# A change to a kernel

A Trainium2 kernel in raw Bass. Each change is traced through the code before it is run; then its result is given, and at the end why.

## The inputs

From the reference program:

~~~python
D_MODEL = 1024
BATCH = 1
SEQ = 256
DEPTH = 1
CHUNK = 64
Q_BLOCK = 128
SB_HEADS = 8
SB_HEAD_DIM = 64
SB_WIDTH = SB_HEADS * SB_HEAD_DIM
RW_HEADS = 8
RW_HEAD_DIM = 64
RW_WIDTH = RW_HEADS * RW_HEAD_DIM
W_LORA = 64
A_LORA = 64
G_LORA = 128
GN_EPS = RW_HEAD_DIM * 1e-5
N_BRANCH = 2
SB_COLS = 3 * SB_WIDTH
RW_COLS = 3 * RW_WIDTH + W_LORA + A_LORA + G_LORA
GATE_COLS = N_BRANCH * D_MODEL
IN_COLS = SB_COLS + RW_COLS + GATE_COLS
D_FF = ((8 * D_MODEL + 3 * 256 - 1) // (3 * 256)) * 256
RMS_EPS = 1e-6
MEM_LEN = 256
ATT_WIDTH = D_MODEL // 2
HEAD_DIM = 64
N_ATT_HEADS = ATT_WIDTH // HEAD_DIM
CONV_WIDTH = D_MODEL - ATT_WIDTH
CONV_K = 3
DILATED_PATTERNS = ((128, 1), (512, 4), (2048, 16))
N_MEM_HEADS = 4
MEM_HEAD_DIM = D_MODEL // N_MEM_HEADS
D_FF_2 = 4 * D_MODEL
NORM_EPS = 1e-6
NEG_INF = -1e30
IN_COLS_2 = 3 * ATT_WIDTH + 3 * CONV_WIDTH
_drawn_inputs = setup_inputs
def setup_inputs(seed=0):
    out = dict(first_inputs(seed))
    for name, value in second_inputs(seed + 1).items():
        if name != "x":
            out[name + "_2"] = value
    return out
def setup_inputs(seed=0):
    import zlib
    import numpy as np
    out = dict(_drawn_inputs(seed))
    spreads = {}
    factors = {'lnx_b': 4.558,
     'g_mix_2': 6.088,
     'g_attn_out_2': 8.0,
     'g_conv_out_2': 8.0,
     'g_xattn_2': 8.0,
     'g_mem_2': 8.0,
     'g_mlp_2': 7.439,
     'g_final_2': 2.725}
    for name, (base, spread) in spreads.items():
        noise = np.random.default_rng([zlib.crc32(name.encode()), seed]).standard_normal(out[name].shape)
        drawn = base * np.exp(spread * noise) if base else spread * noise
        out[name] = __import__('jax').numpy.asarray(drawn.astype(out[name].dtype))
    for name, factor in factors.items():
        out[name] = (out[name] * factor).astype(out[name].dtype)
    return out
~~~

## The kernel

This version passes the check below. Parts that the changes do not touch are left out, as marked.

~~~python
import concourse.bass as bass
from concourse import mybir
from contextlib import ExitStack
import numpy as np
P = 128
SEQ = 256
NT = SEQ // P
D = 1024
KD = D // P
HW = 512
NPAIR = HW // P
HD = 64
# ... lines 13 to 21 left out
RING = 3
UNIT = 2048
# ... lines 24 to 33 left out
def shape_constants():
# ... lines 35 to 50 left out
    for m in (1, 2, 4, 8, 16, 32):
        two = (i // (2 * m)) == (j // (2 * m))
        put(f"level{m}", (two & (i % (2 * m) < m) & (j % (2 * m) >= m)) * 1.0, "f16")
# ... lines 54 to 63 left out
    put("spread", (i == np.arange(HW)[None, :] // HD) * 1.0)
# ... lines 65 to 67 left out
def block_kernel(nc, A, out, dbg=None):
# ... lines 69 to 76 left out
    with ctx:
# ... lines 78 to 80 left out
        def sem(name):
            if name not in sems:
                sems[name] = ctx.enter_context(nc.semaphore(name))
            return sems[name]
        raw = [at(f"raw{i}", 8 * i, [P, UNIT]) for i in range(RING)]
        whi = [at(f"whi{i}", 24 + 16 * i, [P, UNIT], f32r) for i in range(RING)]
        wlo = [at(f"wlo{i}", 32 + 16 * i, [P, UNIT], f32r) for i in range(RING)]
# ... lines 88 to 91 left out
        XR = 85
        xres = at("xres", XR, [P, NT, D])
        A0 = 93
        xh = at("xh", A0, [P, KD, SEQ], f32r)
        xl = at("xl", A0 + 8, [P, KD, SEQ], f32r)
# ... lines 97 to 123 left out
        TT = at("TT", W + 58, [P, NH, P])
# ... lines 125 to 148 left out
        mh = at("mh", A0, [P, KD, SEQ], f32r)
        ml = at("ml", A0 + 8, [P, KD, SEQ], f32r)
# ... lines 151 to 156 left out
        dg = {n: dg_ for n in ("n1", "n2", "n3", "n4", "n5")}
        dg["mem"] = at("dg_mem", W + 25, [P, NT, P])
        one = at("one", 79.25, [P, P])
        rs1 = at("rs1", XR + 6.5, [P, SEQ])
# ... lines 161 to 172 left out
        m2h = at("m2h", W + 28, [P, KD, SEQ], f32r)
        m2l = at("m2l", W + 36, [P, KD, SEQ], f32r)
# ... lines 175 to 177 left out
        km = at("km", W + 59, [P, KD, SEQ])
        crs = at("crs", W + 67, [P, SEQ])
        memh = at("memh", W + 71, [P, KD, SEQ], f32r)
        meml = at("meml", W + 79, [P, KD, SEQ], f32r)
        mem = at("mem", W + 87, [P, NT, D])
        vm = at("vm", W + 87, [P, NT, D])
        qm = at("qm", W, [P, KD, SEQ])
        mp = [at(f"mp{i}", W + 8 + 4 * i, [P, NT, SEQ]) for i in range(2)]
        mq = [at(f"mq{i}", W + 10 + 4 * i, [P, NT, SEQ]) for i in range(2)]
        omh = at("omh", W + 16, [P, KD, SEQ], f32r)
        oml = at("oml", W + 24, [P, KD, SEQ], f32r)
        ORDER = ["n1", "mem", "p1", "n2", "p2", "n3", "att", "n4", "n5", "fin"]
        HALVES = ("p1", "p2", "fin")
        TURNED = ("n1", "mem", "n2", "n3", "att", "n4", "n5")
        LATER = ("n1", "mem", "n2", "n3", "n4", "n5")
# ... lines 193 to 199 left out
        for n in ("T", "hi", "xT"):
            EVENTS[n] = {n: NPAIR if n == "att" else KD for n in TURNED}
        def norm_sem(st, what):
            return sem("norm_" + what)
        def nth(st, what, n):
            return sum(EVENTS[what].get(o, 0) for o in ORDER[:ORDER.index(st)]) + n
        PS = ctx.enter_context(nc.psum_tensor("PS", [P, 8 * 512], f32))
# ... lines 207 to 220 left out
        NORM = {n: 2 + 6 * i for i, n in enumerate(["n1", "p1", "n2", "p2", "n3", "mem", "att", "n4", "n5", "fin"])}
# ... lines 222 to 236 left out
        U_RW = [cols_unit(w_in, RW0 + c) for c in (1536, 512, 768, 0, 256, 1024, 1280)]
# ... lines 238 to 263 left out
        for i in range(FF2_CHUNKS + 1):
            if i < FF2_CHUNKS:
                U_M["u", i] = cols_unit(A["w_up_2"], 256 * i)
            if i:
                U_M["d", i - 1] = rows_unit(A["w_down_2"], 2 * (i - 1), 2)
        NU = len(units)
        PART_O, PART_F, PART_VM, PART_O2, PART_OM, PART_M = 1, 4, 8, 11, 14, 17
        FILL2 = U_CV + U_KM[2:]
        raw_loaded = [sem(f"raw_loaded{i}") for i in range(RING)]
        FF_BODY, FF_TURNS = 2, (FF_CHUNKS - 3) // 2
        FF2_BODY, FF2_TURNS = 6, (FF2_CHUNKS - 4) // 6
# ... lines 275 to 280 stand in the diff
            for t in range(NT):
                sp.dma_start(xres[:, t, :], A["x"][0, t * P:(t + 1) * P, :]).then_inc(sem(f"x_loaded{t}"), 16)
            def load(u, n=0, step=0, shift=0):
                s = u % RING
# ... lines 285 to 292 stand in the diff
                sp.dma_start(raw[s][:].rearrange("p (k n) -> p k n", n=width), src).then_inc(raw_loaded[s], 16)
            for u in range(FF_FIRST):
                load(u)
                if u == RING:
                    sp.dma_start(lora[0:HD, :], A["w_up"][0]).then_inc(sem("lora_loaded"), 16)
                    sp.dma_start(lora[HD:P, :], A["a_up"][0]).then_inc(sem("lora_loaded"), 16)
                    sp.dma_start(gup[:], A["g_up"][0]).then_inc(sem("lora_loaded"), 16)
                    sp.dma_start(cst[:, P:], A["consts"][:, P:]).then_inc(sem("cst_loaded"), 16)
                    sp.dma_start(msk[:], A["masks"]).then_inc(sem("msk_loaded"), 16)
                if u == U_O[1]:
                    sp.wait_ge(sem("rwo"), NT)
                    sp.dma_start(mem[:], A["mem_2"][0].rearrange("(t p) n -> p t n", p=P)).then_inc(sem("mem_loaded"), 16)
                    sp.dma_start(xres[:], A["x"][0].rearrange("(t p) n -> p t n", p=P)).then_inc(sem("x_loaded0"), 16)
                    sp.dma_start(gmix[:], A["norm_mix_post"].rearrange("a n -> (a n)").partition_broadcast(P)).then_inc(sem("gmix_loaded"), 16)
                    sp.dma_start(gffn[:], A["norm_ffn_post"].rearrange("a n -> (a n)").partition_broadcast(P)).then_inc(sem("gffn_loaded"), 16)
                    sp.dma_start(gfin[:], A["g_final_2"].partition_broadcast(P)).then_inc(sem("gfin_loaded"), 16)
            with sp.Fori(0, FF_TURNS) as n:
# ... lines 310 to 313 left out
            with sp.Fori(0, FF2_TURNS) as n:
                for k in range(FF2_STEP):
                    load(FF2_FIRST + k, n, FF2_STEP, 256 * FF2_BODY)
            for u in range(FF2_FIRST + FF2_TURNS * FF2_STEP, NU):
                load(u)
            for i in range(2 * NT):
                sp.wait_ge(sem("result"), i + 1)
                cs_ = slice(512 * (i % 2), 512 * (i % 2) + 512)
                sp.dma_start(out[0, i // 2 * P:(i // 2 + 1) * P, cs_], xn[:, i // 2, cs_]).then_inc(sem("stored"), 16)
            sp.wait_ge(sem("stored"), 16 * 2 * NT)
        @block.tensor
        def _(pe):
            def mm(o, l, r, start, stop, **kw):
                return nc.tensor.matmul(o, l, r, start=start, stop=stop, **kw)
# ... lines 328 to 350 stand in the diff
                        last = mm(o, wl[:, k, fs], hi[:, k, :], False, k == kt - 1)
                    if between and f == 1:
                        between()
                last.then_inc(sem("units_used"), 1)
            def by_token(u, hi, lo, k0, b, first, end, later=0):
                n = units[u][1]
                kt = UNIT // n
                wh, wl = split(u, n, later)
                nc_ = n // 512
                if end:
                    steps = [(k, t, c) for t in range(NT) for c in range(nc_) for k in range(kt)]
                else:
                    steps = [(k, t, c) for k in range(kt) for t in range(NT) for c in range(nc_)]
                for k, t, c in steps:
                    ts = slice(t * P, (t + 1) * P)
                    o = bank(b[t * nc_ + c] if isinstance(b, tuple) else b + t * nc_ + c)
                    ns = slice(c * 512, (c + 1) * 512)
                    mm(o, hi[:, k0 + k, ts], wh[:, k, ns], first and k == 0, False)
                    mm(o, hi[:, k0 + k, ts], wl[:, k, ns], False, False)
                    last = mm(o, lo[:, k0 + k, ts], wh[:, k, ns], False, end and k == kt - 1)
                    if end and k == kt - 1 and (t, c) != (NT - 1, nc_ - 1):
                        last.then_inc(sem("part_done"), 1)
                last.then_inc(sem("units_used"), 1)
            def transpose_scaled(st, src, nf, b):
                for t in range(NT):
                    pe.wait_ge(norm_sem(st, "dg"), nth(st, "dg", t + 1))
                    for f in range(nf):
                        last = mm(PS[:, b * 512 + f * SEQ + t * P:b * 512 + f * SEQ + (t + 1) * P],
                                  src[:, t, f * P:(f + 1) * P], dg[st][:, t, :], True, True)
                        if t == NT - 1:
                            last.then_inc(norm_sem(st, "T"), 1)
            def transpose_in(st, src, b, ready, filler=0):
                for t in range(NT):
                    for f in range(KD):
                        if f % 4 == 0:
                            ready(t, f // 4)
                        if filler and t == 0 and f == 6:
                            pe.wait_ge(sem("km_evac"), filler)
                        last = nc.tensor.transpose(PS[:, b * 512 + f * SEQ + t * P:b * 512 + f * SEQ + (t + 1) * P],
                                                   src[:, t, f * P:(f + 1) * P], C("ident"))
                        if t == NT - 1:
                            last.then_inc(norm_sem(st, "T"), 1)
            def residual_in(st, b, filler=0):
                transpose_in(st, xres, b, lambda t, c: pe.wait_ge(norm_sem(st, "x"), nth(st, "x", 2 * t + c + 1)), filler)
            def scale_row(st, b):
                pe.wait_ge(norm_sem(st, "dg"), nth(st, "dg", 1))
                sts = ("mem", "n2") if st == "n2" else (st,)
                for n, s_ in enumerate(sts):
# ... lines 399 to 412 stand in the diff
                    pe.wait_ge(sem("lora_loaded"), 48)
                    for j in range(NPAIR):
                        mm(PS[:, 4 * 512 + j * SEQ:4 * 512 + (j + 1) * SEQ], lora[0:HD, j * P:(j + 1) * P],
                           rw[0:HD, 12, :], True, True)
                    for j in range(NPAIR):
                        last = mm(PS[:, 6 * 512 + j * SEQ:6 * 512 + (j + 1) * SEQ], lora[HD:P, j * P:(j + 1) * P],
                                  rw[HD:P, 12, :], True, True)
                    last.then_inc(sem("lora_out"), 1)
                if i == 4:
                    pe.wait_ge(sem("kk_sq"), 1)
                    pe.wait_ge(sem("lora_evac"), 1)
# ... lines 424 to 428 left out
            for i, u in enumerate(U_QK):
                pe.wait_ge(sem("out_evac"), i + 6)
                by_feature(u, xh, xl, (i + 7) % 2)
                if i == 0:
                    pe.wait_ge(sem("kk_rs"), 1)
                    for j in range(NPAIR):
                        last = mm(PS[:, 4 * 512 + j * SEQ:4 * 512 + (j + 1) * SEQ], C("spread")[0:NH, j * P:(j + 1) * P], krs[:],
                                  True, True)
                    last.then_inc(sem("kk_spread"), 1)
            for i, u in enumerate(U_V):
                by_token(u, xh, xl, 4 * i, 2, i == 0, i == 1)
# ... lines 440 to 447 left out
            def tokens(tt, qs):
                ts = slice(tt * P, (tt + 1) * P)
                for q in qs:
                    src = (eX, kk, eN, rw)[q]
                    for j in range(NPAIR):
                        s = src[:, 8 + j, ts] if q == 3 else src[:, j, ts]
                        last = nc.tensor.transpose(PS[:, (4 + q) * 512 + j * P:(4 + q) * 512 + (j + 1) * P], s, C("ident"))
                    last.then_inc(sem("tok_T"), 1)
            def pairs(tt, qs):
                ts = slice(tt * P, (tt + 1) * P)
                for q in qs:
                    l, r = ((kk, eX), (eN, eX), (kk, eP), (eN, eP))[q]
                    for g in range(2):
                        b = 2 * q + g
                        if tt == 0 and b < 2:
                            pe.wait_ge(sem("out_evac"), 19 - b)
# ... lines 464 to 469 left out
                        p = slice(HD * g, HD * g + HD)
# ... lines 471 to 488 left out
            def y_spread(tt):
                pe.wait_ge(sem("y_rs"), tt + 1)
                for j in range(NPAIR):
                    last = mm(PS[:, 6 * 512 + j * P:6 * 512 + (j + 1) * P], C("spread")[0:NH, j * P:(j + 1) * P],
# ... lines 493 to 495 left out
            for i in range(NH + 1):
                r = slice(HD * (i % 2), HD * (i % 2) + HD)
                b = 4 + i % 2
                if i < NH:
                    if i == 0:
                        pe.wait_ge(sem("out_evac"), 11)
                    if i >= 2:
                        pe.wait_ge(sem("sb_arg_read"), i - 1)
                    mm(PS[:, b * 512:b * 512 + SEQ], sk[r, i // 2, 0:P], sq[r, i // 2, :], True, False, skip_group_check=True)
                    mm(PS[:, b * 512 + SEQ:b * 512 + 384], sk[r, i // 2, P:SEQ], sq[r, i // 2, P:SEQ], False, True, skip_group_check=True) \
                        .then_inc(sem("sb_z"), 1)
                    pe.wait_ge(sem("out_evac"), i + 10)
                    by_feature(U_G[i], xh, xl, (i + 11) % 2)
                    pe.wait_ge(sem("sb_lf"), i + 1)
                    mm(PS[:, b * 512:b * 512 + 384], C("tri"), st2[i % 2][:], False, False, skip_group_check=True)
                    mm(PS[:, b * 512 + P:b * 512 + SEQ], C("ones"), st2[i % 2][:, SEQ:384], False, True,
                       skip_group_check=True).then_inc(sem("sb_arg"), 1)
# ... lines 513 to 517 left out
                if i >= 1:
# ... lines 519 to 524 left out
                    mm(o, sv[:, 0, h * HD:(h + 1) * HD], st4[h % 2][:, 0:SEQ], True, False, skip_group_check=True)
                    mm(o[:, P:SEQ], sv[:, 1, h * HD:(h + 1) * HD], st4[h % 2][:, SEQ:384], False, True,
                       skip_group_check=True).then_inc(sem("sb_o"), 1)
            for tt in range(NT):
# ... lines 529 to 576 left out
                for h in range(NH):
                    p = slice(HD * (h % 2), HD * (h % 2) + HD)
                    last = mm(PS[p, 6 * 512 + (h // 2) * P:6 * 512 + (h // 2 + 1) * P], at_[:, h * HD:(h + 1) * HD], TT[:, slot(h), :],
                              True, True, skip_group_check=True)
# ... lines 581 to 586 left out
                def y_values(heads):
                    for h in heads:
                        mm(PS[HD * (h % 2):HD * (h % 2) + HD, 3 * 512 + (h // 2) * P:3 * 512 + (h // 2 + 1) * P],
                           vt_[:, h * HD:(h + 1) * HD], RK[:, slot(h), :], False, False, skip_group_check=True)
                for c in range(2):
                    g = 2 * tt + c
                    rs_ = slice(CHUNK * c, CHUNK * c + CHUNK)
                    for j in range(NPAIR):
                        pe.wait_ge(sem("state"), 1 + NPAIR * (g - 1) + j + 1 if g else 1)
                        last = mm(PS[rs_, 512 + j * P:512 + (j + 1) * P], WT[:, j, rs_], St[:, g, j, :], True, True,
                                  skip_group_check=True)
                    last.then_inc(sem("u_mm"), 1)
                    if c == 0:
                        for j in range(NPAIR):
                            mm(PS[:, 3 * 512 + j * P:3 * 512 + j * P + CHUNK], St[:, g, j, :], eP[:, j, g * CHUNK:(g + 1) * CHUNK],
                               j == 0, False, skip_group_check=True)
                        y_values(range(2))
                    else:
                        for j in range(NPAIR):
                            mm(PS[:, 3 * 512 + j * P + CHUNK:3 * 512 + (j + 1) * P], St[:, g, j, :],
                               eP[:, j, g * CHUNK:(g + 1) * CHUNK], False, False, skip_group_check=True)
                    pe.wait_ge(sem("u_ready"), g + 1)
                    if g < 3:
                        for j in range(NPAIR):
                            o = PS[:, 2 * 512 + j * P:2 * 512 + (j + 1) * P]
                            js = slice(j * P, (j + 1) * P)
# ... lines 613 to 617 left out
                for h in range(NH):
                    last = mm(PS[HD * (h % 2):HD * (h % 2) + HD, 3 * 512 + (h // 2) * P:3 * 512 + (h // 2 + 1) * P],
                              Uc[:, h * HD:(h + 1) * HD], RB[:, slot(h), :], False, h == NH - 1, skip_group_check=True)
                last.then_inc(sem("y_mm"), 1)
            y_sum(1)
            by_feature(U_SO[0], sboh, sbol, 0, None, lambda: y_squares(1))
            y_spread(1)
            by_feature(U_SO[1], sboh, sbol, 2)
            pe.wait_ge(sem("rwo"), NT)
            for i in range(2):
                pe.wait_ge(sem("merge_a"), i + 1)
                by_feature(U_RO[i], rwoh, rwol, 2 * i)
# ... lines 630 to 635 left out
            pe.wait_ge(norm_sem("mem", "xT"), nth("mem", "xT", KD))
            by_feature(U_KM[0], memh, meml, 3)
# ... lines 638 to 657 left out
            by_feature(U_KM[1], memh, meml, 3)
            residual_in("n3", 0, 2)
            for i, u in enumerate(U_QK2):
                if i >= 2:
                    pe.wait_ge(sem("out2_evac"), i - 1)
                by_feature(u, xh, xl, i % 2, None if i else "n3")
                if i == 0:
                    scale_row("n3", 4)
            for i, u in enumerate(U_V2):
                by_token(u, xh, xl, 4 * i, 2, i == 0, i == 1)
# ... lines 668 to 677 left out
            def head_out(h):
                pe.wait_ge(sem("d_q"), h + 1)
                hs = slice(h * HD, (h + 1) * HD)
# ... lines 681 to 683 left out
            for i in range(NH):
                r = slice(HD * (i % 2), HD * (i % 2) + HD)
# ... lines 686 to 693 left out
                if i < 6:
                    by_feature(FILL2[i], xh, xl, i % 2)
                else:
                    by_feature(FILL2[i], memh, meml, i % 2)
# ... lines 698 to 716 left out
            for i, u in enumerate(U_O2):
                if i < 2:
                    pe.wait_ge(norm_sem("att", "xT"), nth("att", "xT", NPAIR))
# ... lines 720 to 727 left out
            for i in range(2):
                by_feature(U_QM[i], xh, xl, i, None if i else "n4")
# ... lines 730 to 759 left out
            by_feature(U_QM[2], xh, xl, 0)
# ... lines 761 to 763 left out
            by_feature(U_QM[3], xh, xl, 1)
# ... lines 765 to 773 left out
            def mlp(i, n=0):
                later = FF2_STEP * n
                if i < FF2_CHUNKS:
                    if i >= 2:
                        pe.wait_ge(sem("mlp_out"), i - 1 + FF2_BODY * n)
                    by_feature(U_M["u", i], xh, xl, i % 2, None if i else "n5", None, later)
# ... lines 780 to 792 left out
        def _(pool):
            nc.gpsimd.memset(one[:], 1.0).then_inc(sem("ones_set"), 1)
            pool.wait_ge(sem("msk_loaded"), 16)
            for tt in range(NT):
                for v in range(6):
                    for g in range(2):
# ... lines 799 to 807 left out
                        gs = slice(4 * g, 4 * g + 4)
# ... lines 809 to 816 left out
        def _(act):
            chain = [0]
            def A_(o, i, f, **kw):
                return nc.scalar.activation(o, i, f, **kw)
# ... lines 821 to 824 left out
            def hi(u, n=0, step=0):
                if u >= NU:
                    return
                act.wait_ge(raw_loaded[u % RING], 16 * (u // RING + 1) + 16 * (step // RING) * n)
                if u >= RING:
                    act.wait_ge(sem("units_used"), u - RING + 1 + step * n)
                A_(whi[u % RING][:], raw[u % RING][:], ACT.Copy).then_inc(sem("hi_done"), 1)
            def after(u):
                hi(u + RING)
                act.wait_ge(sem("units_used"), u + 1)
            def deviation(st, src, ready, width=D):
                c = NORM[st]
                for t in range(NT):
                    ready(t)
                    A_(junk[:, 0:width], src(t), ACT.Square, accum_out=col(c + t)).then_inc(norm_sem(st, "sq"), 1)
                    act.wait_ge(norm_sem(st, "sq"), nth(st, "sq", t + 1))
                    A_(col(c + 2 + t), col(c + t), ACT.Sqrt, scale=1.0 / width, bias=col(EPS)).then_inc(norm_sem(st, "sd"), 1)
            def part_ready(base, u, t, c):
                if (t, c) == (NT - 1, 1):
                    act.wait_ge(sem("units_used"), u + 1)
                else:
                    act.wait_ge(sem("part_done"), base + 2 * t + c + 1)
            def deviation_halves(st, src, ready):
                c = NORM[st]
                for t in range(NT):
                    ready(t, 0)
                    A_(junk[:, 0:512], src(t, 0), ACT.Square, accum_out=col(c + t)).then_inc(norm_sem(st, "sq"), 1)
                    act.wait_ge(norm_sem(st, "sq"), nth(st, "sq", 2 * t + 1))
                    link(A_(col(SQ2 + t), col(c + t), ACT.Identity, scale=1.0 / D, bias=col(EPS)))
                    ready(t, 1)
                    A_(junk[:, 512:D], src(t, 1), ACT.Square, accum_out=col(c + 4 + t)).then_inc(norm_sem(st, "sq"), 1)
                    act.wait_ge(norm_sem(st, "sq"), nth(st, "sq", 2 * t + 2))
                    A_(col(c + 2 + t), col(c + 4 + t), ACT.Sqrt, scale=1.0 / D, bias=col(SQ2 + t)).then_inc(norm_sem(st, "sd"), 1)
            def squares(st, src, t):
                if t:
                    act.wait_ge(norm_sem(st, "sq"), nth(st, "sq", t))
                A_(junk[:], src, ACT.Square, accum_out=col(NORM[st] + t)).then_inc(norm_sem(st, "sq"), 1)
            def root(st):
                c = NORM[st]
                act.wait_ge(norm_sem(st, "sq"), nth(st, "sq", NT))
                A_(col(c + 2, NT), col(c, NT), ACT.Sqrt, scale=1.0 / D, bias=col(EPS)).then_inc(norm_sem(st, "sd"), 1)
            def row_out(st, dst, b, n=SEQ):
                act.wait_ge(norm_sem(st, "row"), nth(st, "row", 1))
                A_(dst, PS[:, b * 512:b * 512 + n], ACT.Copy).then_inc(norm_sem(st, "rs"), 1)
            def round_T(st, g, dst, f0, fs, b):
                for f in fs:
                    act.wait_ge(norm_sem(st, "T"), nth(st, "T", f // 2 * 2 + 2))
                    A_(dst[:, f0 + f, :], PS[:, b * 512 + f * SEQ:b * 512 + (f + 1) * SEQ], ACT.Copy, scale=par_col(g, f)) \
                        .then_inc(norm_sem(st, "hi"), 1)
            act.dma_start(cst[:, 0:P], A["consts"][:, 0:P]).then_inc(sem("ident_loaded"), 16)
# ... lines 875 to 892 stand in the diff
            for i, u in enumerate(U_RW):
                after(u)
                if i == 1:
                    act.wait_ge(sem("mixed"), 1)
                    A_(rw[0:HD, 12, :], rw[0:HD, 12, :], ACT.Tanh)
                    A_(rw[:, 13, :], rw[:, 13, :], ACT.Sigmoid).then_inc(sem("lora_in"), 1)
                if i == 3:
                    act.wait_ge(sem("lora_out"), 1)
                    for j in range(NPAIR):
                        A_(sg[:, j, :], PS[:, 4 * 512 + j * SEQ:4 * 512 + (j + 1) * SEQ], ACT.Sigmoid, bias=par_col("w0", j))
                    for j in range(NPAIR):
# ... lines 904 to 919 left out
            act.wait_ge(norm_sem("n1", "dg"), nth("n1", "dg", 1))
            for t in range(NT):
                A_(sv[:, t, :], bank(2 + t), ACT.Copy, scale=col(NORM["n1"] + 4 + t)).then_inc(sem("sv_ready"), 1)
# ... lines 923 to 938 left out
            def tok_evac(tt, qs):
                for q in qs:
                    act.wait_ge(sem("tok_T"), 4 * tt + q + 1)
                    if q == 0 and tt == 0:
                        act.wait_ge(sem("units_used"), U_G[7] + 1)
                    A_((at_, bt_, kt_, vt_)[q][:], bank(4 + q), ACT.Copy).then_inc(sem("tok_evac"), 1)
            tok_evac(0, (0, 1))
            act.wait_ge(sem("sb_o"), NH)
            for j in range(2):
                A_(sboh[:, 2 * j:2 * j + 2, :], bank(6 + j).rearrange("p (f t) -> p f t", f=2), ACT.Copy).then_inc(sem("sbo_hi"), 1)
# ... lines 949 to 955 left out
            def y_round(tt):
                act.wait_ge(sem("y_done"), tt + 1)
                A_(rwoh[:, :, tt * P:(tt + 1) * P], yc[:, :, tt * P:(tt + 1) * P], ACT.Copy).then_inc(sem("rwo_hi"), 1)
            act.wait_ge(sem("out_evac"), 19)
# ... lines 960 to 963 left out
            for tt in range(NT):
# ... lines 965 to 967 left out
                for v in range(1, 6):
                    for g in range(2):
                        act.wait_ge(sem("inv_g"), 10 * tt + 2 * (v - 1) + g + 1)
                        A_(halves(Gm[v % 2][:, 4 * g:4 * g + 4, :].rearrange("p e t -> p (e t)"), v, 0),
                           bank(g)[:, 0:4 * HD].rearrange("p (a b) -> p a b", b=2 ** v), ACT.Copy) \
# ... lines 973 to 982 left out
                A_(AV[:], bank(7), ACT.Copy).then_inc(sem("av_evac"), 1)
                act.wait_ge(sem("wt_mm"), tt + 1)
                A_(WT[:].rearrange("p j t -> p (j t)"), bank(6), ACT.Copy).then_inc(sem("wt_evac"), 1)
                act.wait_ge(sem("u0_mm"), tt + 1)
                A_(U0[:], bank(0), ACT.Copy).then_inc(sem("u0_evac"), 1)
                act.wait_ge(sem("y_mm"), tt + 1)
                A_(yT[:, :, tt * P:(tt + 1) * P], bank(3).rearrange("p (j t) -> p j t", j=NPAIR), ACT.Copy) \
# ... lines 990 to 995 left out
            for i, u in enumerate(U_RO):
                act.wait_ge(sem("merge_sum"), i + 1)
                A_(mh[:, 4 * i:4 * i + 4, :], gates[:, 4 * i:4 * i + 4, :], ACT.Copy).then_inc(sem("merged_hi"), 1)
# ... lines 999 to 1005 left out
            round_T("mem", "g_mem_2", memh, 0, range(KD), 0)
# ... lines 1007 to 1009 left out
            def pre(st, g, b, filler=0):
                act.wait_ge(norm_sem(st, "x"), nth(st, "x", 2))
                squares(st, xres[:, 0, :], 0)
                if filler:
                    act.wait_ge(sem("units_used"), U_KM[filler - 1] + 1)
                    A_(km[:, 2 * filler - 2:2 * filler, :], bank(3).rearrange("p (f t) -> p f t", f=2), ACT.Copy) \
                        .then_inc(sem("km_evac"), 1)
                round_T(st, g, xh, 0, range(KD), b)
                act.wait_ge(norm_sem(st, "x"), nth(st, "x", 4))
# ... lines 1019 to 1025 left out
            def ffn(i, n=0):
# ... lines 1027 to 1033 left out
                if i >= 2:
                    act.wait_ge(sem("units_used"), U_F["d", i - 2] + 1 + FF_STEP * n)
                A_(fh[i % 2][:].rearrange("p f t -> p (f t)"), fb[i % 2][:], ACT.Copy).then_inc(sem("ff_hi"), 1)
# ... lines 1037 to 1055 left out
            for t in range(NT):
                A_(v2[:, t, :], bank(2 + t), ACT.Copy, scale=col(NORM["n3"] + 4 + t)).then_inc(sem("v2_ready"), 1)
            for i in range(NH + 1):
# ... lines 1059 to 1068 left out
                if 1 <= i <= NH:
# ... lines 1070 to 1073 left out
                    A_(dq[h % 2][:], PS[:, (2 + h % 2) * 512:(2 + h % 2) * 512 + 384], ACT.Copy).then_inc(sem("d_q"), 1)
# ... lines 1075 to 1080 left out
            round_T("att", "g_attn_out_2", m2h, 0, range(NPAIR), 6)
# ... lines 1082 to 1084 left out
            def values_evac(t):
                for c in range(2):
                    part_ready(PART_VM, U_VM[3], t, c)
                    A_(vm[:, t, c * 512:(c + 1) * 512], bank(VM_BANKS[2 * t + c]), ACT.Copy, scale=col(NORM["mem"] + 4 + t)) \
                        .then_inc(sem("vm_ready"), 1)
            values_evac(0)
            for j in range(NPAIR):
                act.wait_ge(sem("conv_n"), j + 1)
                A_(m2h[:, 4 + j, :], cv[:, 0, j, :], ACT.Copy).then_inc(sem("conv_hi"), 1)
# ... lines 1094 to 1110 left out
            def weights_evac(h):
# ... lines 1112 to 1114 left out
                A_(mq[h % 2][:].rearrange("p m t -> p (m t)"), bank(4 + h % 2), ACT.Copy).then_inc(sem("m_q"), 1)
            def outputs_hi(h):
                act.wait_ge(sem("m_o"), h + 1)
                A_(omh[:, 2 * h:2 * h + 2, :], bank(6 + h % 2).rearrange("p (e t) -> p e t", e=2), ACT.Copy) \
# ... lines 1119 to 1138 left out
            def mlp(i, n=0):
                later = FF2_BODY * n
                act.wait_ge(sem("mlp_out"), i + 1 + later)
                if i >= 2:
                    act.wait_ge(sem("units_used"), U_M["d", i - 2] + 1 + FF2_STEP * n)
# ... lines 1144 to 1154 left out
            deviation_halves("fin", lambda t, h: xres[:, t, 512 * h:512 * h + 512],
                             lambda t, h: act.wait_ge(norm_sem("fin", "x"), nth("fin", "x", 2 * t + h + 1)))
        @block.vector
        def _(dve):
# ... lines 1159 to 1164 left out
            def lo(u, n=0, step=0):
                if u >= NU:
                    return
                dve.wait_ge(sem("hi_done"), u + 1 + step * n)
                V.tensor_tensor(wlo[u % RING][:], raw[u % RING][:], whi[u % RING][:].bitcast(f32), ALU.subtract) \
                    .then_inc(sem("unit_split"), 1)
            def diagonal(st):
                c = NORM[st]
                for t in range(NT):
                    dve.wait_ge(norm_sem(st, "sd"), nth(st, "sd", t + 1))
                    link(V.reciprocal(col(c + 4 + t), col(c + 2 + t)))
                    V.tensor_scalar(dg[st][:, t, :], C("ident"), col(c + 4 + t), None, ALU.mult).then_inc(norm_sem(st, "dg"), 1)
            def inverse(st):
                c = NORM[st]
                dve.wait_ge(norm_sem(st, "sd"), nth(st, "sd", 1))
# ... lines 1180 to 1183 left out
            def spread(row):
                return row.unsqueeze(1).broadcast_to([P, 2, SEQ])
            def two(b):
                return bank(b).rearrange("p (f t) -> p f t", f=2)
            def rest_T(st, g, hi_, lo_, f0, fs, b):
                for f in fs:
                    dve.wait_ge(norm_sem(st, "hi"), nth(st, "hi", f // 2 * 2 + 2))
                    V.scalar_tensor_tensor(out=lo_[:, f0 + f, :], in0=PS[:, b * 512 + f * SEQ:b * 512 + (f + 1) * SEQ],
                                           scalar=par_col(g, f), in1=hi_[:, f0 + f, :].bitcast(f32),
                                           op0=ALU.mult, op1=ALU.subtract).then_inc(norm_sem(st, "xT"), 1)
            V.memset(col(EPS), 1e-6)
# ... lines 1195 to 1210 stand in the diff
                s = stg[i % 2]
# ... lines 1212 to 1218 stand in the diff
                    r = RW_TILE[i] + f
                    last = V.scalar_tensor_tensor(out=rw[:, r, :], in0=diff[:, f, :], scalar=par_col("mu_rw", r),
                                                  in1=s[:, f, 1:SEQ + 1], op0=ALU.mult, op1=ALU.add)
                last.then_inc(sem("mixed"), 1)
                lo(u + RING)
                if i == 2:
                    dve.wait_ge(sem("mixed"), 3)
                    for j in range(NPAIR):
                        last = V.tensor_scalar(kk[:, j, :], rw[:, 4 + j, :], par_col("k_k", j), None, ALU.mult)
                    link(last)
                    V.tensor_tensor(kq[:], kk[:], kk[:], ALU.mult).then_inc(sem("kk_sq"), 1)
                if i == 4:
# ... lines 1231 to 1235 left out
                    V.tensor_tensor(sg[:], cs[:], sg[:], ALU.subtract).then_inc(sem("cs"), 1)
                if i == 5:
                    for j in range(NPAIR):
                        link(V.tensor_scalar(eP[:, j, :], ag[:, j, :], 1.0, par_col("k_a", j), ALU.subtract, ALU.mult))
# ... lines 1240 to 1252 left out
            def queries(i):
                dst = (sq, sk)[i // 2]
                dve.wait_ge(sem("units_used"), U_QK[i] + 1)
                V.scalar_tensor_tensor(out=dst[:, 2 * (i % 2):2 * (i % 2) + 2, :], in0=two((i + 7) % 2),
                                       scalar=HD ** -0.5 if i < 2 else 1.0, in1=spread(rs1[:]), op0=ALU.mult, op1=ALU.mult) \
                    .then_inc(sem("out_evac"), 1)
                lo(U_QK[i] + RING)
# ... lines 1260 to 1276 left out
            lo(U_V[0] + RING)
# ... lines 1278 to 1289 left out
            lo(U_V[1] + RING)
            for i in range(NH):
# ... lines 1292 to 1298 left out
                if i:
                    lo(U_G[i - 1] + RING)
# ... lines 1301 to 1305 left out
                V.tensor_tensor(gates[:, 2 * i:2 * i + 2, :], two((i + 11) % 2), spread(rs1[:]), ALU.mult).then_inc(sem("out_evac"), 1)
# ... lines 1307 to 1317 left out
            def y_center(tt):
                dve.wait_ge(sem("y_sum"), tt + 1)
                t = slice(tt * P, (tt + 1) * P)
                V.scalar_tensor_tensor(out=yc[:, :, t], in0=bank(6).rearrange("p (j t) -> p j t", j=NPAIR), scalar=-1.0 / HD,
                                       in1=yT[:, :, t], op0=ALU.mult, op1=ALU.add).then_inc(sem("yc_ready"), 1)
            def y_inverse(tt):
                dve.wait_ge(sem("y_sd"), tt + 1)
                t = slice(tt * P, (tt + 1) * P)
                V.reciprocal(grs[:, t], grs[:, t]).then_inc(sem("y_rs"), 1)
            def y_scale(tt):
                dve.wait_ge(sem("y_spread"), tt + 1)
                t = slice(tt * P, (tt + 1) * P)
# ... lines 1330 to 1332 left out
            def y_rest(tt):
                dve.wait_ge(sem("rwo_hi"), tt + 1)
                t = slice(tt * P, (tt + 1) * P)
                V.tensor_tensor(rwol[:, :, t], yc[:, :, t], rwoh[:, :, t].bitcast(f32), ALU.subtract).then_inc(sem("rwo"), 1)
            pair_evac(0, (0, 1))
            for j in range(2):
                dve.wait_ge(sem("sbo_hi"), j + 1)
                V.tensor_tensor(sbol[:, 2 * j:2 * j + 2, :], bank(6 + j).rearrange("p (f t) -> p f t", f=2),
                                sboh[:, 2 * j:2 * j + 2, :].bitcast(f32), ALU.subtract).then_inc(sem("sb_evac"), 2)
            for tt in range(NT):
                if tt:
                    pair_evac(tt, (0, 1))
                for g in range(2):
                    gs = slice(4 * g, 4 * g + 4)
                    dve.wait_ge(sem("xm"), 12 * tt + g + 1)
                    V.tensor_tensor(TT[:, gs, :], Xm[0][:, gs, :], mask4(C("ident")), ALU.add).then_inc(sem("inv_tt"), 1)
                for g in range(2):
                    gs = slice(4 * g, 4 * g + 4)
# ... lines 1351 to 1354 left out
                if tt == 0:
                    V.memset(St[:, 0], 0.0).then_inc(sem("state"), 1)
                    lo(U_G[NH - 1] + RING)
                for v in range(1, 6):
                    for g in range(2):
                        gs = slice(4 * g, 4 * g + 4)
                        dve.wait_ge(sem("inv_up"), 10 * tt + 2 * (v - 1) + g + 1)
                        if v < 5:
                            part = halves(Tm[:, gs, :].rearrange("p e t -> p (e t)"), v, 0)
                            V.tensor_tensor(part, part, bank(2 + g)[:, 0:4 * HD].rearrange("p (a b) -> p a b", b=2 ** v), ALU.add) \
                                .then_inc(sem("inv_t"), 1)
                        part = halves(TT[:, gs, :].rearrange("p e t -> p (e t)"), v, 1)
                        V.tensor_tensor(part, part, bank(4 + g)[:, 0:4 * HD].rearrange("p (a b) -> p a b", b=2 ** v), ALU.add) \
# ... lines 1368 to 1372 left out
                for c in range(2):
                    g = 2 * tt + c
                    r = slice(CHUNK * c, CHUNK * c + CHUNK)
# ... lines 1376 to 1388 left out
            def gate(i, u, base):
                dve.wait_ge(sem("units_used"), u + 1)
# ... lines 1391 to 1396 left out
            lo(U_SO[0] + RING)
            gate(1, U_SO[1], 0).then_inc(sem("merge_a"), 1)
            lo(U_SO[1] + RING)
            for i, u in enumerate(U_RO):
# ... lines 1401 to 1404 left out
                V.tensor_tensor(ml[:, 4 * i:4 * i + 4, :], gates[:, 4 * i:4 * i + 4, :], mh[:, 4 * i:4 * i + 4, :].bitcast(f32),
                                ALU.subtract).then_inc(sem("merged"), 1)
                lo(u + RING)
            inverse("mem")
            for u in U_O[:2]:
                lo(u + RING)
            rest_T("mem", "g_mem_2", memh, meml, 0, range(KD), 0)
            lo(U_O[2] + RING)
            def part_ready(base, u, t, c):
                if (t, c) == (NT - 1, 1):
                    dve.wait_ge(sem("units_used"), u + 1)
                else:
                    dve.wait_ge(sem("part_done"), base + 2 * t + c + 1)
            def post(st, gain, loaded, b, then):
# ... lines 1419 to 1421 left out
                for t in range(NT):
                    for c in range(2):
                        h = slice(512 * c, 512 * c + 512)
                        dve.wait_ge(norm_sem(st, "sq"), nth(st, "sq", 2 * t + c + 1))
                        V.tensor_tensor(tmp[:, t, h], bank(b + 2 * t + c), gain[:, h], ALU.mult).then_inc(norm_sem(st, "y"), 1)
                    dve.wait_ge(norm_sem(st, "sd"), nth(st, "sd", t + 1))
                    link(V.reciprocal(col(n + 4 + t), col(n + 2 + t)))
                    dve.wait_ge(norm_sem(st, "y"), nth(st, "y", 2 * t + 2))
                    for c in range(2):
                        h = slice(512 * c, 512 * c + 512)
                        V.scalar_tensor_tensor(out=xres[:, t, h], in0=tmp[:, t, h], scalar=col(n + 4 + t), in1=xres[:, t, h],
                                               op0=ALU.mult, op1=ALU.add).then_inc(norm_sem(then, "x"), 1)
            def residual(base, u, b, then):
                for t in range(NT):
                    for c in range(2):
                        h = slice(512 * c, 512 * c + 512)
                        part_ready(base, u, t, c)
                        V.tensor_tensor(xres[:, t, h], xres[:, t, h], bank(b + 2 * t + c), ALU.add).then_inc(norm_sem(then, "x"), 1)
            def pre(st, g, b, u):
                rest_T(st, g, xh, xl, 0, range(KD), b)
                inverse(st)
                if u not in (U_F["d", FF_CHUNKS - 1], U_O[3]):
                    lo(u - 1 + RING)
# ... lines 1445 to 1456 left out
            dve.wait_ge(norm_sem("n2", "rs"), nth("n2", "rs", 1))
            def ffn(i, n=0):
                later = FF_BODY * n
                dve.wait_ge(sem("units_used"), U_F["g", i] + 1 + FF_STEP * n)
                if i >= 2:
                    dve.wait_ge(sem("ff_out"), i - 1 + later)
                V.tensor_tensor(pair(fa[i % 2]), two(2 * (i % 2)), spread(rs), ALU.mult).then_inc(sem("ff_gate"), 1)
                lo(U_F["g", i] + RING, n, FF_STEP)
                dve.wait_ge(sem("units_used"), U_F["u", i] + 1 + FF_STEP * n)
                if i >= 2:
                    dve.wait_ge(sem("ff_hi"), i - 1 + later)
                V.tensor_tensor(pair(fb[i % 2]), two(2 * (i % 2) + 1), spread(rs), ALU.mult).then_inc(sem("ff_up"), 1)
# ... lines 1469 to 1472 left out
                V.tensor_tensor(fl[i % 2][:].rearrange("p f t -> p (f t)"), fb[i % 2][:],
                                fh[i % 2][:].rearrange("p f t -> p (f t)").bitcast(f32), ALU.subtract).then_inc(sem("ff_h"), 1)
# ... lines 1475 to 1487 left out
            dve.wait_ge(norm_sem("n3", "rs"), nth("n3", "rs", 1))
            for i, u in enumerate(U_QK2):
                dst = (q2, k2)[i // 2]
                dve.wait_ge(sem("units_used"), u + 1)
                V.tensor_tensor(dst[:, 2 * (i % 2):2 * (i % 2) + 2, :], two(i % 2), spread(rs), ALU.mult).then_inc(sem("out2_evac"), 1)
# ... lines 1493 to 1496 left out
            for i in range(NH):
# ... lines 1498 to 1511 left out
                dve.wait_ge(sem("units_used"), FILL2[i] + 1)
                dst = cv[:, i // 2, 2 * (i % 2):2 * (i % 2) + 2, :] if i < 6 else km[:, 2 * (i - 4):2 * (i - 4) + 2, :]
                V.tensor_tensor(dst, two(i % 2), spread(rs if i < 6 else rs_mem), ALU.mult).then_inc(sem("out2_evac"), 1)
# ... lines 1515 to 1555 left out
            def mem_queries(i):
                dve.wait_ge(sem("units_used"), U_QM[i] + 1)
                V.tensor_tensor(qm[:, 2 * i:2 * i + 2, :], two(i % 2), spread(rs), ALU.mult).then_inc(sem("qm_evac"), 1)
            dve.wait_ge(norm_sem("n4", "rs"), nth("n4", "rs", 1))
# ... lines 1560 to 1576 left out
            for h in range(MEM_HEADS):
                dve.wait_ge(sem("om_hi"), h + 1)
                V.tensor_tensor(oml[:, 2 * h:2 * h + 2, :], bank(6 + h % 2).rearrange("p (e t) -> p e t", e=2),
                                omh[:, 2 * h:2 * h + 2, :].bitcast(f32), ALU.subtract).then_inc(sem("om"), 2)
# ... lines 1581 to 1584 left out
            dve.wait_ge(norm_sem("n5", "rs"), nth("n5", "rs", 1))
            def mlp(i, n=0):
                later = FF2_BODY * n
                dve.wait_ge(sem("units_used"), U_M["u", i] + 1 + FF2_STEP * n)
# ... lines 1589 to 1598 left out
                V.tensor_tensor(fl[i % 2][:].rearrange("p f t -> p (f t)"), fb[i % 2][:],
                                fh[i % 2][:].rearrange("p f t -> p (f t)").bitcast(f32), ALU.subtract).then_inc(sem("mlp_h"), 1)
# ... lines 1601 to 1613 left out
            for t in range(NT):
                dve.wait_ge(norm_sem("fin", "sd"), nth("fin", "sd", t + 1))
# ... lines 1616 to 1640 left out
~~~

## The check

Each version is built for the chip and then run in the instruction-level simulator with its race detector on. The run must end, and the outputs must be finite and agree with the reference within bounds. A version can fail by a data race, a semaphore race, a deadlock, NaN or inf, wrong values, a read of memory that it has not written, or a refusal by the build. The simulator fills memory that was never written with NaN and refuses most reads of bytes that still belong to an earlier tile. The race detector takes semaphore waits and drains, with what follows from them, as order. Queue order serves between TensorE's matmuls and transposes, except in the row-tile case below; on another engine it does not order a compute instruction's write after an earlier compute instruction's read, whatever the distance. It also counts as data races, when nothing orders them, two engines on one PSUM bank and 32-partition quadrant, reads included; two matmuls from different row tiles of one tiling mode into one bank and quadrant; and two Pool instructions in which different Q7 cores both read or both write the same 16 partitions, the cores being counted from each operand's start partition. A wait on an engine's compute instruction covers its earlier compute instructions. Most reads of SBUF or PSUM bytes last written under another tensor's name are refused, padding included.

## Change 1, to the kernel above

~~~diff
--- before.py
+++ after.py
@@ -275,6 +275,8 @@
         FF_STEP, FF2_STEP = 3 * FF_BODY, 2 * FF2_BODY
         FF_FIRST, FF2_FIRST = U_F["g", 2], U_M["u", 2]
         VM_BANKS = (0, 1, 4, 5)
+        RW_BANK = [(0, 1, 3)[i % 3] for i in range(len(U_RW))]
+        EARLY = {0: UNIT // 4, 1: UNIT // 2}
         block = ctx.enter_context(nc.Block())
         @block.sync
         def _(sp):
@@ -285,8 +287,9 @@
                 src, width = units[u]
                 src = src(shift * n)
                 if u == 0:
-                    sp.dma_start(raw[0][:, 0:UNIT // 2].rearrange("p (k n) -> p k n", n=width), src[:, 0:KD // 2]).then_inc(sem("half_loaded"), 16)
-                    sp.dma_start(raw[0][:, UNIT // 2:].rearrange("p (k n) -> p k n", n=width), src[:, KD // 2:]).then_inc(raw_loaded[0], 16)
+                    for q in range(4):
+                        sp.dma_start(raw[0][:, q * EARLY[0]:(q + 1) * EARLY[0]].rearrange("p (k n) -> p k n", n=width),
+                                     src[:, 2 * q:2 * q + 2]).then_inc(sem("quarter_loaded") if q < 3 else raw_loaded[0], 16)
                     return
                 if u >= RING:
                     sp.wait_ge(sem("unit_split"), u - RING + 1 + step * n)
@@ -328,23 +331,37 @@
             def slot(h):
                 return 4 * (h % 2) + h // 2
             def split(u, n, later=0):
-                if u:
+                if u not in EARLY:
                     pe.wait_ge(sem("unit_split"), u + 1 + later)
-                else:
-                    pe.wait_ge(sem("half_split"), 1)
                 return (whi[u % RING][:].rearrange("p (k n) -> p k n", n=n),
                         wlo[u % RING][:].rearrange("p (k n) -> p k n", n=n))
             def by_feature(u, hi, lo, b, st=None, between=None, later=0):
                 n = units[u][1]
                 kt = UNIT // n
                 wh, wl = split(u, n, later)
+                if u in EARLY:
+                    for k in range(kt):
+                        if k * n % EARLY[u] == 0:
+                            part = k * n // EARLY[u] + 1
+                            if part * EARLY[u] < UNIT:
+                                pe.wait_ge(sem(f"part_split{u}"), part)
+                            else:
+                                pe.wait_ge(sem("unit_split"), u + 1)
+                        if st:
+                            pe.wait_ge(norm_sem(st, "xT"), nth(st, "xT", max(k + 1, 2)))
+                        for f in range(n // P):
+                            o = PS[:, b * 512 + f * SEQ:b * 512 + (f + 1) * SEQ]
+                            fs = slice(f * P, (f + 1) * P)
+                            mm(o, wh[:, k, fs], hi[:, k, :], k == 0 and f == 0, False, skip_group_check=True)
+                            mm(o, wh[:, k, fs], lo[:, k, :], False, False, skip_group_check=True)
+                            last = mm(o, wl[:, k, fs], hi[:, k, :], False, k == kt - 1, skip_group_check=True)
+                    last.then_inc(sem("units_used"), 1)
+                    return
                 for f in range(n // P):
                     o = PS[:, b * 512 + f * SEQ:b * 512 + (f + 1) * SEQ]
                     for k in range(kt):
                         if st and f == 0:
                             pe.wait_ge(norm_sem(st, "xT"), nth(st, "xT", max(k + 1, 2)))
-                            if u == 0 and k == kt // 2:
-                                pe.wait_ge(sem("unit_split"), 1)
                         fs = slice(f * P, (f + 1) * P)
                         mm(o, wh[:, k, fs], hi[:, k, :], k == 0, False)
                         mm(o, wh[:, k, fs], lo[:, k, :], False, False)
@@ -399,14 +416,19 @@
                     for t in range(NT):
                         last = mm(PS[:, b * 512 + n * SEQ + t * P:b * 512 + n * SEQ + (t + 1) * P], one[:], dg[s_][:, t, :], True, True)
                 last.then_inc(norm_sem(st, "row"), 1)
+            def turn_over(n):
+                for _ in range(n):
+                    mm(PS[:, 3 * 512:3 * 512 + P], one[:], one[:], True, True)
+            pe.wait_ge(sem("ones_set"), 1)
+            turn_over(9)
             pe.wait_ge(sem("ident_loaded"), 16)
             transpose_in("n1", xres, 4, lambda t, c: pe.wait_ge(sem(f"x_loaded{t}"), 16))
+            turn_over(6)
             for i, u in enumerate(U_RW):
-                if i >= 2:
-                    pe.wait_ge(sem("out_evac"), i - 1)
-                by_feature(u, xh, xl, i % 2, None if i else "n1")
-                if i == 0:
-                    pe.wait_ge(sem("ones_set"), 1)
+                if i >= 3:
+                    pe.wait_ge(sem("out_evac"), i - 2)
+                by_feature(u, xh, xl, RW_BANK[i], None if i else "n1")
+                if i == 1:
                     scale_row("n1", 2)
                 if i == 2:
                     pe.wait_ge(sem("lora_in"), 1)
@@ -875,18 +897,24 @@
             act.dma_start(par[:], A["params"]).then_inc(sem("par_loaded"), 16)
             nc.scalar.preload_act_table_set("sqrt_and_others")
             act.wait_ge(sem("eps_set"), 1)
-            act.wait_ge(sem("half_loaded"), 16)
-            A_(whi[0][:, 0:UNIT // 2], raw[0][:, 0:UNIT // 2], ACT.Copy).then_inc(sem("half_hi"), 1)
             act.wait_ge(sem("par_loaded"), 16)
-            round_T("n1", "norm_mix_pre", xh, 0, range(KD // 2), 4)
-            act.wait_ge(raw_loaded[0], 16)
-            A_(whi[0][:, UNIT // 2:], raw[0][:, UNIT // 2:], ACT.Copy).then_inc(sem("hi_done"), 1)
-            round_T("n1", "norm_mix_pre", xh, 0, range(KD // 2, KD), 4)
+            def hi_part(u, q):
+                w = EARLY[u]
+                whole = (q + 1) * w == UNIT
+                A_(whi[u][:, q * w:(q + 1) * w], raw[u][:, q * w:(q + 1) * w], ACT.Copy) \
+                    .then_inc(sem("hi_done" if whole else f"part_hi{u}"), 1)
+            for q in range(4):
+                round_T("n1", "norm_mix_pre", xh, 0, range(2 * q, 2 * q + 2), 4)
+                act.wait_ge(sem("quarter_loaded") if q < 3 else raw_loaded[0], 16 * (q + 1) if q < 3 else 16)
+                hi_part(0, q)
+            act.wait_ge(raw_loaded[1], 16)
+            for q in range(2):
+                hi_part(1, q)
             for t in range(NT):
                 act.wait_ge(sem(f"x_loaded{t}"), 16)
                 squares("n1", xres[:, t, :], t)
             root("n1")
-            for u in range(1, RING):
+            for u in range(2, RING):
                 hi(u)
             row_out("n1", rs1[:], 2)
             nc.scalar.preload_act_table_set("sigmoid_and_others")
@@ -1195,16 +1223,23 @@
             V.memset(col(GEPS), HD * 1e-5).then_inc(sem("eps_set"), 1)
             dve.wait_ge(sem("ident_loaded"), 16)
             dve.wait_ge(sem("par_loaded"), 16)
-            for half, fs, ready, done in ((slice(0, UNIT // 2), range(KD // 2), "half_hi", "half_split"),
-                                          (slice(UNIT // 2, UNIT), range(KD // 2, KD), "hi_done", "unit_split")):
-                dve.wait_ge(sem(ready), 1)
-                V.tensor_tensor(wlo[0][:, half], raw[0][:, half], whi[0][:, half].bitcast(f32), ALU.subtract).then_inc(sem(done), 1)
-                rest_T("n1", "norm_mix_pre", xh, xl, 0, fs, 4)
+            def lo_part(u, q):
+                w = EARLY[u]
+                whole = (q + 1) * w == UNIT
+                p_ = slice(q * w, (q + 1) * w)
+                dve.wait_ge(sem("hi_done" if whole else f"part_hi{u}"), u + 1 if whole else q + 1)
+                V.tensor_tensor(wlo[u][:, p_], raw[u][:, p_], whi[u][:, p_].bitcast(f32), ALU.subtract) \
+                    .then_inc(sem("unit_split" if whole else f"part_split{u}"), 1)
+            for q in range(4):
+                rest_T("n1", "norm_mix_pre", xh, xl, 0, range(2 * q, 2 * q + 2), 4)
+                lo_part(0, q)
+            for q in range(2):
+                lo_part(1, q)
             inverse("n1")
             for i in range(2):
                 last = V.memset(stg[i][:, :, 0:1], 0.0)
             link(last)
-            for u in range(1, RING):
+            for u in range(2, RING):
                 lo(u)
             dve.wait_ge(norm_sem("n1", "rs"), nth("n1", "rs", 1))
             for i, u in enumerate(U_RW):
@@ -1212,7 +1247,7 @@
                 dve.wait_ge(sem("units_used"), u + 1)
                 if i:
                     dve.wait_ge(sem("mixed"), i)
-                V.tensor_tensor(s[:, :, 1:SEQ + 1], two(i % 2), spread(rs1[:]), ALU.mult).then_inc(sem("out_evac"), 1)
+                V.tensor_tensor(s[:, :, 1:SEQ + 1], two(RW_BANK[i]), spread(rs1[:]), ALU.mult).then_inc(sem("out_evac"), 1)
                 dve.wait_ge(sem("out_evac"), i + 1)
                 link(V.tensor_tensor(diff[:], s[:, :, 0:SEQ], s[:, :, 1:SEQ + 1], ALU.subtract))
                 for f in range(2):
~~~

### Trace

1. The hunks, in the diff's order:
   - Constants: `RW_BANK` = 0,1,3,0,1,3,0 for seven units, and `EARLY` = {0: 512, 1: 1024}.
   - SP: unit 0 loads as four DMAs into quarters of `raw[0]`. The first three increment `quarter_loaded`, the fourth `raw_loaded[0]`.
   - PE `split`: no wait for units 0 and 1.
   - PE `by_feature`: an early branch, k outer and f inner, with waits on `part_split{u}` and `unit_split`.
   - PE start: `ones_set` wait moved up, `turn_over` writes bank 3, `out_evac` wait becomes i-2 from i=3, and `scale_row` runs after i=1.
   - ACT: `round_T` by pairs, `hi_part` for units 0 and 1, and `hi(u)` from 2.
   - DVE: `rest_T` by pairs, `lo_part`, `lo(u)` from 2, and evacuation from `RW_BANK[i]`.

2. Unit 0 load. Width is 256, with 8 k-blocks. Quarter q covers `raw[0]` columns 512q to 512q+511, and source `2*q:2*q+2` is 2 blocks of 256, so the shapes agree. All four quarters are covered once. No `wait_ge` stands between the four `sp.dma_start` calls, and the `return` follows them, so all can be in flight together.

3. Who waits on them? ACT runs `act.wait_ge(sem("quarter_loaded") if q < 3 else raw_loaded[0], 16 * (q + 1) if q < 3 else 16)`. The values are 16, 32 and 48 on `quarter_loaded`, then 16 on `raw_loaded[0]`. Can the wait for 16 be met without quarter 0 having landed? A DMA's 16 is made of increments from up to 16 engines that finish independently. The Trainium skill's DMA page ("Why a DMA increments its semaphore by 16") says that two DMAs in flight on one semaphore can fill each other's count, and that completion is not FIFO per issuing engine. For example, 15 increments from quarter 0 and 1 from quarter 1 give 16 while one engine's share of quarter 0 is outstanding.

4. Does something else order the three? The `round_T` before each wait hangs on `norm_sem("n1","T")`, which comes from PE transposes of `xres` after `x_loaded0/1`. Those semaphores belong to other DMAs and say nothing about quarter 0. The wait for 32 has the same flaw, because quarter 2 can contribute to it. Only 48 is a full total. The consumer at 16 is `hi_part(0, 0)`, reading `raw[0][:, 0:512]`, so the ambiguity also leaves that read unordered with the DMA write. The suspicion stands.

5. How do the other shared counts compare? `lora_loaded` has three DMAs but its printed PE wait is for 48, the total. SP's `stored` wait is for the full 64. `raw_loaded[s]` is reused only after `unit_split` of the slot's previous unit. The printed waits there do not accept a partial sum of concurrent DMAs. `quarter_loaded` does so, at 16 and at 32.

6. Split semaphores. `part_hi0` reaches 1,2,3, and `lo_part(0,q)` waits q+1. The fourth part increments `hi_done` to 1, and `lo_part(0,3)` waits 1. Unit 1: `part_hi1` reaches 1, `hi_done` 2, and `lo_part(1,1)` waits 2. `hi(2)` gives 3 and `lo(2)` waits 3. `unit_split` goes 1,2,3. These counts close.

7. PE waits. Unit 0 at k=0,2,4 waits `part_split0` 1,2,3, and at k=6 `unit_split` 1. Unit 1 at k=0 waits `part_split1` 1, and at k=4 `unit_split` 2. The `xT` waits are 2,2,3,...,8, produced by pairs. This closes.

8. Are the two interleaved groups in one bank a fault? Start is set only on the first matmul with k=0, f=0. By the skill's PSUM page this clears the bits of the whole 2 KiB bank over the quadrants written, so f=1 overwrites first and then adds. No second start clears f=0. Values are right.

9. Banks. i=3 reuses bank 0 after `out_evac` 1 and i=4 bank 1 after 2. i=5 reuses bank 3 after 3, and i=6 bank 0 after 4. U_QK[0] uses bank 1 after `out_evac` 6, which covers i=4. U_QK[1] uses bank 0 after 7. U_V uses bank 3 after later evacuations than i=5's. `turn_over` writes bank 3 with PE only, before unit 2, and its result is not read. Lines 424-428, which follow `kk_sq`, are left out, so their bank cannot be compared with bank 3.

10. `scale_row("n1", 2)` writes bank 2, columns 0-255, which `row_out` reads. Is there a cycle? It needs `dg` from DVE `inverse`, which needs ACT `root`, which comes after `hi_part(1,1)`. None of those waits for unit 1's matmuls. DVE's evacuation waits `rs` after `lo(2)`. No cycle appears.

11. `one` is set by Pool, and PE waits `ones_set` 1 before the first `turn_over`. Slot reuse: load(3) waits `unit_split` 1, which follows all four `lo_part` calls, and each of those follows its `hi_part`. `raw_loaded[0]` then goes from 16 to 32 for unit 3, as `hi(3)` expects. This closes.

12. Weighing: the one fault found is the shared `quarter_loaded`. Three concurrent DMAs feed it, and waits for 16 and 32 can be met by different sets of increments. It is present regardless of timing, and is met near the start at ACT's first quarter wait. The dependent `raw[0]` read is a data race only as its consequence. The forecast is a report of a semaphore race on that wait.

Verdict before the run: it fails with a semaphore race (chance of passing: 7 in 100).

### Result

The version failed with a semaphore race.

~~~text
SemaphoreRace: Activation (I-5768) waits for semaphore $105 quarter_loaded >= 16, which can be met by SP (I-176) (incremented it to 16) and also by SP (I-178) (incremented it to 48): on hardware the wait may pass after either.
~~~

## Trying a fix

Steps 3 and 4 found this fault. SP's I-176 and I-178 are two of the quarter DMAs on `quarter_loaded` ($105), and either may complete the count of 16 that Activation's I-5768 waits for. The wait for 32 has the same slip. Each quarter needs its own semaphore.

~~~diff
--- before.py
+++ after.py
@@ -290,5 +290,5 @@
                     for q in range(4):
                         sp.dma_start(raw[0][:, q * EARLY[0]:(q + 1) * EARLY[0]].rearrange("p (k n) -> p k n", n=width),
-                                     src[:, 2 * q:2 * q + 2]).then_inc(sem("quarter_loaded") if q < 3 else raw_loaded[0], 16)
+                                     src[:, 2 * q:2 * q + 2]).then_inc(sem(f"quarter_loaded{q}") if q < 3 else raw_loaded[0], 16)
                     return
                 if u >= RING:
@@ -906,5 +906,5 @@
             for q in range(4):
                 round_T("n1", "norm_mix_pre", xh, 0, range(2 * q, 2 * q + 2), 4)
-                act.wait_ge(sem("quarter_loaded") if q < 3 else raw_loaded[0], 16 * (q + 1) if q < 3 else 16)
+                act.wait_ge(sem(f"quarter_loaded{q}") if q < 3 else raw_loaded[0], 16)
                 hi_part(0, q)
             act.wait_ge(raw_loaded[1], 16)
~~~

Each quarter's semaphore now has one DMA, so 16 is its full total and orders the matching `hi_part(0, q)` read. `raw_loaded[0]` keeps its counts for later units. The patch needs two more semaphores. The main remaining risk is a fault hidden behind the first: bank 3 now serves units 2 and 5, and its use in the left-out lines 424-428 cannot be checked. Chance of passing: 85 in 100.

The patched version passed the check.

The pass confirms that three separate counts, each waited for at 16, satisfy the race detector, the build and the value check; the patched version was not run on a chip. The patch cures the fault and gives up neither the four quarter loads nor their overlap, at the price of two more semaphores. The printed code shows no other place to mend. The bank 3 risk from left-out lines did not show in this check.

## Why change 1 failed

The deciding rule is in the Trainium skill's DMA page: two DMAs in flight on one semaphore can fill each other's count, so among DMAs issued without waits between them, a transfer that is waited for before the others have landed needs its own semaphore. The skill reports stale data observed on trn2 in this pattern; this kernel was not run on a chip.

The kernel before the change gave its two halves separate semaphores, `half_loaded` and `raw_loaded[0]`.

The trace in hindsight. Steps 2 to 4 decided it, and they hold. The message confirms the wait for 16; that 32 is also ambiguous follows from the code but was not reported. Step 9 left open whether bank 3 meets left-out lines after `kk_sq`; the patched version keeps those banks and passes, which settles it for the check only. The interleaved groups in step 8 and the early waits in steps 6, 7 and 10 also stand unchanged in the patched version.

To carry over. When one DMA is divided into several issued without waits between them, check that each partial wait has its own semaphore; on a shared one, only the full total identifies what has landed.
